# A change to a kernel

A Trainium2 kernel in raw Bass. Each change is traced through the code before it is run; then its result is given, and at the end why.

## The inputs

From the reference program:

~~~python
D_MODEL = 2048
BATCH = 1
SEQ = 256
DEPTH = 2
N_MIXERS = 4
N_REPEAT = max(DEPTH // N_MIXERS, 1)
BLK = 128
NEG = -1e30
EPS = 1e-6
F32 = jnp.float32
REL_BUCKETS = 32
REL_MAX_DIST = 2048
REL_HEADS = 32
MLA_HEADS = 16
MLA_Q_RANK = 512
MLA_KV_RANK = 512
MLA_NOPE = 128
MLA_ROPE = 64
MLA_V = 128
ROPE_THETA = 10000.0
SWA_Q_HEADS = 32
SWA_KV_HEADS = 4
SWA_HEAD_DIM = 64
SWA_WINDOW = 128
DIL_HEADS = 32
DIL_HEAD_DIM = 64
DIL_PAIRS = ((128, 1), (512, 4), (2048, 16))
FOX_HEADS = 16
FOX_HEAD_DIM = 128
D_FF = 5632
CONV_WIDTH = 3
kernel_name = 'hybrid_interleaved_mla_swa_dilated_fox'
_drawn_inputs = setup_inputs
def setup_inputs(seed: int = 0) -> dict:
    key = jax.random.key(seed)
    ks = iter(jax.random.split(key, 32))
    R, D = N_REPEAT, D_MODEL
    def w(shape, fan_in):
        return jax.random.normal(next(ks), shape, F32) * fan_in ** -0.5
    def gain(shape):
        return 1.0 + 0.02 * jax.random.normal(next(ks), shape, F32)
    def small(shape, scale):
        return scale * jax.random.normal(next(ks), shape, F32)
    x = jax.random.normal(next(ks), (BATCH, SEQ, D), F32)
    offset = jax.random.randint(next(ks), (BATCH, 1), 0, 1024, dtype=jnp.int32)
    positions = offset + jnp.arange(SEQ, dtype=jnp.int32)[None, :]
    swa_qkv = (SWA_Q_HEADS + 2 * SWA_KV_HEADS) * SWA_HEAD_DIM
    return {
        'x': x,
        'positions': positions,
        'rel_bias': small((REL_BUCKETS, REL_HEADS), 0.3),
        'norm_mix': gain((DEPTH, D)),
        'norm_ffn': gain((DEPTH, D)),
        'mla_w_in': w((R, D, MLA_Q_RANK + MLA_KV_RANK + MLA_ROPE), D),
        'mla_g_q': gain((R, MLA_Q_RANK)),
        'mla_g_kv': gain((R, MLA_KV_RANK)),
        'mla_w_qb': w((R, MLA_Q_RANK, MLA_HEADS * (MLA_NOPE + MLA_ROPE)), MLA_Q_RANK),
        'mla_w_kvb': w((R, MLA_KV_RANK, MLA_HEADS * (MLA_NOPE + MLA_V)), MLA_KV_RANK),
        'mla_w_o': w((R, MLA_HEADS * MLA_V, D), MLA_HEADS * MLA_V),
        'swa_w_qkv': w((R, D, swa_qkv), D),
        'swa_b_qkv': small((R, swa_qkv), 0.02),
        'swa_sinks': small((R, SWA_Q_HEADS), 0.5),
        'swa_w_o': w((R, SWA_Q_HEADS * SWA_HEAD_DIM, D), SWA_Q_HEADS * SWA_HEAD_DIM),
        'swa_b_o': small((R, D), 0.02),
        'dil_w_qkv': w((R, D, 3 * DIL_HEADS * DIL_HEAD_DIM), D),
        'dil_w_o': w((R, DIL_HEADS * DIL_HEAD_DIM, D), DIL_HEADS * DIL_HEAD_DIM),
        'fox_w_in': w((R, D, 3 * FOX_HEADS * FOX_HEAD_DIM + FOX_HEADS), D),
        'fox_b_f': 2.0 + small((R, FOX_HEADS), 0.5),
        'fox_w_o': w((R, FOX_HEADS * FOX_HEAD_DIM, D), FOX_HEADS * FOX_HEAD_DIM),
        'ffn_w_in': w((DEPTH, D, 2 * D_FF), D),
        'ffn_conv_w': w((DEPTH, CONV_WIDTH, 2 * D_FF), CONV_WIDTH),
        'ffn_conv_b': small((DEPTH, 2 * D_FF), 0.01),
        'ffn_w_out': w((DEPTH, D_FF, D), D_FF),
        'final_norm': gain((D,)),
    }
def setup_inputs(seed=0):
    import zlib
    import numpy as np
    out = dict(_drawn_inputs(seed))
    spreads = {}
    factors = {'norm_mix': 5.507,
     'norm_ffn': 2.704,
     'mla_g_q': 8.0,
     'mla_g_kv': 8.0,
     'swa_b_qkv': 3.205,
     'swa_sinks': 31.234,
     'swa_b_o': 24.264,
     'ffn_conv_b': 5.372,
     'final_norm': 7.424}
    for name, (base, spread) in spreads.items():
        noise = np.random.default_rng([zlib.crc32(name.encode()), seed]).standard_normal(out[name].shape)
        drawn = base * np.exp(spread * noise) if base else spread * noise
        out[name] = __import__('jax').numpy.asarray(drawn.astype(out[name].dtype))
    for name, factor in factors.items():
        out[name] = (out[name] * factor).astype(out[name].dtype)
    return out
~~~

## The kernel

This version passes the check below. Parts that the changes do not touch are left out, as marked.

~~~python
import math
from contextlib import ExitStack
import numpy as np
import concourse.bass as bass
from concourse import mybir
F32 = mybir.dt.float32
F32R = mybir.dt.float32r
I32 = mybir.dt.int32
ALU = mybir.AluOpType
ACT = mybir.ActivationFunctionType
P = 128
T = 256
# ... lines 13 to 24 left out
SLOTS = 4
# ... lines 26 to 28 left out
AHEAD_2 = 6
# ... lines 30 to 40 left out
        self.c0, self.n, self.g0, self.ng = chunk0, chunks, group0, groups
        self.c1, self.g1 = chunk0 + chunks, group0 + groups
def phases():
    out, c, g = {}, 0, 0
    for name, n, m in (("a_in", 18, 3), ("a_q", 16, 8), ("a_kv", 16, 8), ("a_out", 32, 4),
# ... lines 46 to 50 left out
PH, CHUNKS = phases()
XP = 8
OP0 = {"x": 0, "lat": 8, "a_out": 10, "f0_in": 14, "f0_out": 25, "b_out": 29, "f1_in": 33}
SQ0 = {"lat": 0, "a_out": 2, "f0_out": 6, "b_out": 10}
NORM_SQ = [None, 1, 2, 6, 10, 14]
UNITS_A, UNITS_B = HEADS_A // 2, HEADS_B // 2
Q_AHEAD = [2 * QCOLS if 2 * k + AHEAD_2 + 1 < 2 * UNITS_A else CH for k in range(UNITS_A)]
def b_count(g):
    first = g.c if g.i is None else g.c + g.k
    n = g + 1 - sum(PH[p].ng for p in ("a_q", "a_out", "f0_out", "b_out") if first > PH[p].g0)
# ... lines 61 to 69 left out
class Lin:
    def __init__(self, c, k=0, i=None):
        self.c, self.k, self.i = c, k, i
    def __add__(self, d):
        return Lin(self.c + d, self.k, self.i)
    def __sub__(self, d):
        return self + (-d)
    def times(self, m):
        return Lin(self.c * m, self.k * m, self.i)
    def over(self, d):
        assert self.i is None or self.k % d == 0
        return Lin(self.c // d, self.k // d, self.i)
    def mod(self, d):
        assert self.i is None or self.k % d == 0
        return self.c % d
    @property
    def v(self):
        return self.c if self.i is None else self.i * self.k + self.c
def sl(n, size):
    return slice(n.v, n.v + size) if n.i is None else bass.ds(n.v, size)
# ... lines 90 to 95 left out
        self.eng, self.sem, self.n, self.at = eng, sem, 0, None
# ... lines 97 to 100 left out
    def sync(self):
        self.eng.wait_ge(self.sem, Lin(self.n, *(self.at or ())).v)
# ... lines 103 to 110 left out
        self.n, self.at = n0 + (end - start) * per, None
def build(nc, xt, x_rows, final_gain, positions, rel_bias, params, weights, swa_b_v, swa_sinks, c_ident, c_invf, c_mask,
# ... lines 113 to 117 left out
        at = top[0]
# ... lines 119 to 140 left out
    eps = new("eps", [P, 1])
# ... lines 142 to 146 left out
    fence = new("fence", [P, 12])
# ... lines 148 to 160 left out
    q_low = place("q_low", [P, 2, T], F32R, ra + 15360)
# ... lines 162 to 177 left out
    q_halves = [place(f"q_halves{k}", [P, 4, 2, T], F32R, r_o + 24576 * k) for k in range(2)]
# ... lines 179 to 199 left out
    with ctx:
# ... lines 201 to 228 left out
        chunk_used = sem("chunk_used")
# ... lines 230 to 238 left out
        pool_done = sem("pool_done")
# ... lines 240 to 256 left out
        rope_low_made = sem("rope_low_made")
        rope_lo = sem("rope_lo")
# ... lines 259 to 281 left out
        def _(sp):
            def x_tiles(q):
                sp.dma_start(h[:, 2 * q:2 * q + 2, :], xt[:, 2 * q * T:2 * (q + 1) * T]).then_inc(x_in[q], 16)
            def load(n, cols=CH):
                s = n.mod(SLOTS)
                if n.i is not None or n.c >= SLOTS:
                    sp.wait_ge(lo_ready, (n - (SLOTS - 1)).v)
                sp.dma_start(raw[s][:, 0:cols], weights[sl(n.times(P), P), 0:cols]).then_inc(raw_full[s], 16)
# ... lines 290 to 326 left out
        def _(pe):
# ... lines 328 to 358 left out
            def banks_of(g):
                if g.i is not None or g.c >= 2:
# ... lines 361 to 410 left out
            def q_group(k):
                b0 = 3 * (k + 1).mod(2)
                pe.wait_ge(banks_free, (k + (ph.g0 - 1)).v)
                for c in range(2):
                    n = k.times(2) + (ph.c0 + c)
# ... lines 416 to 494 left out
            def scores_a(u, bank):
# ... lines 496 to 498 left out
                pe.wait_ge(rope_lo, u // 2 + 1)
# ... lines 500 to 504 left out
                for hh in range(2):
                    for q0, keys, o in blocks:
                        for k in range(2):
                            z = mm(ps[:, bank + hh, o:o + keys], q_halves[u // 4][:, u % 4, hh, q0:q0 + P], k_halves[:, k, 0:keys],
# ... lines 509 to 525 left out
            def groups(ph, op, kts, first_wait, norm=None, rs_cols=False, start=0, end=None):
                per = kts // 2
                turns = (ph.n // (2 * per)) if end is None else end
                def body(i, first=False):
                    for gi in range(2):
                        g = Lin(ph.g0 + gi, 2, i)
                        if first and gi == 1 and norm is not None:
                            pe.wait_ge(norm_root_taken, norm + 1)
                        b0 = banks_of(g)
                        for c in range(start if first and gi == 0 else 0, per):
# ... lines 536 to 539 left out
                            if first and gi == 0 and c == 4 and norm is not None:
# ... lines 541 to 548 left out
            attention(0, UNITS_A, scores_a, values_a, attention_banks(PH["a_out"]), PH["a_kv"],
                      lambda: kv_chunk(Lin(PH["a_kv"].g1 - 1), Lin(PH["a_kv"].c1 - 1), 1), early_chunk(PH["a_out"], 1, 0))
            groups(PH["a_out"], op_att, KT, att_wait(0), start=EARLY)
            groups(PH["f0_in"], op_in, KT, op_wait(OP0["a_out"]), norm=3)
# ... lines 553 to 679 left out
        def _(act):
            f = nc.scalar.activation
            def split(n, cols=CH):
                if n.i is None and n.c >= CHUNKS:
                    return
                s = n.mod(SLOTS)
                act.wait_ge(raw_full[s], (n.over(SLOTS).times(16) + 16).v)
                if n.i is not None or n.c >= SLOTS:
                    act.wait_ge(chunk_used, (n - (SLOTS - 1)).v)
                f(w_hi[s][:, 0:cols], raw[s][:, 0:cols], ACT.Copy).then_inc(hi_ready, 1)
            def b_half(g, last_chunk, tiles=4):
                act.wait_ge(chunk_used, (last_chunk + 1).v)
                if g.i is not None or g.c >= 1:
                    act.wait_ge(banks_free, g.v)
                b0 = 4 * g.mod(2)
                f(half_b[:, 0:tiles, :], ps[:, b0:b0 + tiles, T:2 * T], ACT.Copy).then_inc(b_copied, 1)
            def op_high(k, dst):
                act.wait_ge(operand_in_cv, (k - (OP0["lat"] - 1)).v)
                f(dst, cv[:, :, :], ACT.Copy).then_inc(operand_hi, 1)
# ... lines 699 to 701 left out
            def norm_root(norm, dst, bank, width, cols=None):
                act.wait_ge(norm_sum, norm + 1)
                act.wait_ge(const_set, 1)
                z = f(dst, ps[:, bank, 0:T], ACT.Sqrt, bias=eps[:, 0:1], scale=1.0 / width)
                if cols is not None:
                    z = f(rs_col[:, cols:cols + 2], ps[:, bank, T:T + 2], ACT.Sqrt, bias=eps[:, 0:1], scale=1.0 / width)
                z.then_inc(norm_root_taken, 1)
            act.dma_start(par[:, 0:P], params[:, 0:P]).then_inc(par_in, 16)
            act.wait_ge(const_set, 1)
            f(rs_col[:, 0:1], eps[:, 0:1], ACT.Sqrt)
            act.wait_ge(par_in, 16)
            def x_high(m):
                return f(op_in[:, m, 0, :], h[:, m, :], ACT.Copy, scale=par[:, PC_MIX + m:PC_MIX + m + 1])
            for q in range(SLOTS):
                act.wait_ge(x_in[q], 16)
                x_high(2 * q).then_inc(first_x_hi, 1)
                act.wait_ge(first_raw[q], 16)
                f(w_hi[q][:, 0:COLS], raw[q][:, 0:COLS], ACT.Copy).then_inc(first_hi, 1)
                x_high(2 * q + 1).then_inc(operand_hi, 1)
                act.wait_ge(raw_full[q], 16)
                f(w_hi[q][:, COLS:CH], raw[q][:, COLS:CH], ACT.Copy).then_inc(hi_ready, 1)
            for q in range(SLOTS, XP):
                act.wait_ge(x_in[q], 16)
                x_high(2 * q)
                x_high(2 * q + 1).then_inc(operand_hi, 1)
                split(Lin(q))
            ph = PH["a_in"]
            for c in range(AHEAD, ph.n + AHEAD_2):
                split(Lin(c), CH if c < ph.n else 2 * QCOLS)
                if c in (12, 13):
                    half = c - 12
                    act.wait_ge(x_rows_in[half], 2 * 16)
                    f(x_tok[:, half, :], x_tok[:, half, :], ACT.Square, accum_out=rs_col[:, 4 + half:5 + half]).then_inc(x_rms, 1)
                if c == 13:
                    act.wait_ge(x_rms, 2)
                    f(rs_col[:, 0:2], rs_col[:, 4:6], ACT.Sqrt, bias=eps[:, 0:1], scale=1.0 / D).then_inc(x_rms, 1)
                if c == 16:
                    act.wait_ge(norm_sum, 1)
                    f(inv_rms[:, :], ps[:, 3, 0:T], ACT.Copy).then_inc(norm_root_taken, 1)
                    latent_root(1, rsq[:, :], 2, scale=(NOPE + ROPE) ** -0.5)
                if c == 19:
                    act.wait_ge(angle_ready, 1)
                    f(sin[:, :], sin[:, :], ACT.Sin)
                    f(cos[:, :], cos[:, :], ACT.Sin).then_inc(trig_ready, 1)
                if c == 11:
                    b_half(Lin(0), Lin(7))
                if c == 17:
                    b_half(Lin(1), Lin(15))
                    op_high(Lin(OP0["lat"]), op_lat[:, 0:4, 0, :])
                if c == 20:
                    b_half(Lin(2), Lin(17), tiles=1)
                if c == 21:
                    act.wait_ge(bias_row_product, 1)
                    f(brow[:, :], ps[0:HEADS_B, 6, 0:384], ACT.Copy).then_inc(brow_ready, 1)
            ph = PH["a_q"]
            def q_group(k, cols):
                act.wait_ge(chunk_used, (k.times(2) + (ph.c0 + 2)).v)
                b0 = 3 * (k + 1).mod(2)
                f(q_nope[:, sl(k.times(2), 2), :], ps[:, b0, :].rearrange("p (m t) -> p m t", m=2),
                  ACT.Copy).then_inc(q_ready, 1)
                act.wait_ge(banks_free, (k + ph.g0).v)
                f(q_rope[:, sl(k, 1), :], ps[:, b0 + 1, 0:T], ACT.Copy).then_inc(banks_free, 1)
                for c in range(2):
                    split(k.times(2) + (ph.c0 + AHEAD_2 + c), cols)
                    if c == 0 and k.c == 5:
                        op_high(Lin(OP0["lat"] + 1), op_lat[:, 4:8, 0, :])
            for k in range(UNITS_A):
                q_group(Lin(k), Q_AHEAD[k])
                if k == 2:
                    latent_root(2, rsk[:, :], 7)
            ph = PH["a_kv"]
            def kv_group(k, between=None):
                g = k + ph.g0
                b0 = 4 * g.mod(2)
# ... lines 776 to 807 stand in the diff
                    act.wait_ge(maxima_done, (u + u0 + 1).v)
                    for hh in range(2):
                        for q, cols in ((0, slice(0, P)), (1, slice(P, 384))):
                            k = 2 * hh + q
                            z = f(scores_sb[:, p, hh, cols], scores_sb[:, p, hh, cols], ACT.Exp,
                                  bias=neg_max[:, p, k:k + 1], accum_out=exp_sums[:, p, k:k + 1])
                    z.then_inc(exps_done, 1)
                def pt_copy(u):
                    act.wait_ge(probs_transposed, (u + u0 + 1).v)
                    if u.i is not None or u.c >= 2:
                        act.wait_ge(outputs_done, (u + u0 - 1).v)
                    f(probs_t[u.mod(2)][:, :, :], ps[:, banks[1]:banks[1] + 2, 0:384],
                      ACT.Copy).then_inc(probs_t_copied, 1)
                def o_high(u):
                    act.wait_ge(outputs_done, (u + u0 + 1).v)
                    out_high(u).then_inc(outputs_hi, 1)
                def step(u, ahead=True):
                    if u.i is not None or u.c >= 2:
                        o_high(u - 2)
                    if ahead:
                        exps(u + 1)
                    pt_copy(u)
                exps(Lin(0))
# ... lines 831 to 836 stand in the diff
                step(Lin(units - 1), ahead=False)
                split(Lin(PH["a_out"].c0 + SLOTS))
                o_high(Lin(units - 2))
                o_high(Lin(units - 1))
            banks = attention_banks(PH["a_out"])
            attention(0, UNITS_A, banks, lambda: kv_group(Lin(7)),
                      lambda u, o=banks[2]: f(op_att[:, sl(u.times(2), 2), 0, :],
                                  ps[:, o + u.mod(2), :].rearrange("p (m t) -> p m t", m=2), ACT.Copy))
            for c in range(SLOTS + 1, AHEAD):
                split(Lin(PH["a_out"].c0 + c))
            def residual(ph, kts, k0, second=False):
                per = kts // 2
                def body(i, t=0):
                    for j in range(2 * per):
                        split(Lin(ph.c0 + AHEAD + j + 2 * per * t, 2 * per, i))
                        gi, at = divmod(j, per)
                        if at == per - 3 and k0 is not None:
                            op_high(Lin(k0 + gi + 2 * t, 2, i), op_in[:, sl(Lin(4 * gi + 8 * t, 8, i), 4), 0, :])
                if second:
                    body(None, 1)
                else:
                    repeat(act, 0, 2, body)
            def ffn_in(ph, layer, k0):
                def body(i):
                    for j in range(16):
                        split(Lin(ph.c0 + AHEAD + j, 16, i))
                        if j in (3, 11):
                            gi = j // 8
                            b_half(Lin(ph.g0 + gi, 2, i), Lin(ph.c0 + 8 * gi + 7, 16, i))
                        if j == 8:
                            act.wait_ge(conv_ready, Lin(FFN_TURNS * layer + 1, 1, i).v)
                            f(cg[:, :, :], cg[:, :, :], ACT.Silu).then_inc(silu_ready, 1)
                        if j == 14:
                            op_high(Lin(k0, 1, i), op_ffn[layer][:, sl(Lin(0, 4, i), 4), 0, :])
                repeat(act, 0, FFN_TURNS, body)
            act.wait_ge(bias_out, 16)
            act.wait_ge(par_in, 16)
            residual(PH["a_out"], KT, OP0["a_out"])
            norm_root(3, inv_rms[:, :], 4 - 4 * (PH["f0_in"].g0 % 2), D)
            ffn_in(PH["f0_in"], 0, OP0["f0_in"])
            residual(PH["f0_out"], FT, OP0["f0_out"])
            norm_root(4, inv_rms[:, :], 4 - 4 * (PH["b_in"].g0 % 2), D, cols=2)
            ph = PH["b_in"]
            for j in range(SLOTS):
                split(Lin(ph.c0 + AHEAD + j))
            b_half(Lin(ph.g0), Lin(ph.c0 + 7), tiles=2)
            def both_halves(dst, kv):
                for d in range(2):
                    z = f(dst[64 * d:64 * d + 64, :], cv[64 * (kv % 2):64 * (kv % 2) + 64, kv // 2, :], ACT.Copy)
                z.then_inc(k_both_ready, 1)
            for n in range(Q0 - 4, Q0):
                split(Lin(n))
            act.wait_ge(k_ready, 1)
            for kv in range(KV_B):
                both_halves(k_both[:, kv, :], kv)
            for n in range(Q0, Q0 + 6):
                split(Lin(n))
            def exps_b(u):
                p = u % 2
                act.wait_ge(maxima_done, UNITS_A + u + 1)
                for hh in range(2):
                    for q, cols in ((0, slice(0, 129)), (1, slice(129, 386))):
                        k = 2 * hh + q
                        z = f(scores_b[:, p, hh, cols], scores_b[:, p, hh, cols], ACT.Exp,
                              bias=neg_max[:, p, k:k + 1], accum_out=exp_sums[:, p, k:k + 1])
                z.then_inc(exps_done, 1)
            def pt_copy_b(u):
                act.wait_ge(probs_transposed, UNITS_A + u + 1)
                if u >= 2:
                    act.wait_ge(outputs_done, UNITS_A + u - 1)
                f(probs_tb[u % 2][:, :, :], ps[:, 2:4, 0:384], ACT.Copy).then_inc(probs_t_copied, 1)
            def o_high_b(u):
                act.wait_ge(outputs_done, UNITS_A + u + 1)
                f(op_att[:, u, 0, :], ps[:, 2, 0:T], ACT.Copy).then_inc(outputs_hi, 1)
# ... lines 911 to 934 left out
            def scale_rows(half):
                act.wait_ge(y_rs_ready, half + 1)
                for q in range(2):
                    cols = slice(q * COLS, (q + 1) * COLS)
                    f(yt[:, half, cols], yt[:, half, cols], ACT.Copy, scale=y_rs[:, half:half + 1]).then_inc(y_act, 1)
# ... lines 940 to 959 left out
        def _(dve):
            v = nc.vector
            done = Steps(dve, dve_done)
            def split(n, cols=CH):
                if n.i is None and n.c >= CHUNKS:
                    return
                s = n.mod(SLOTS)
                dve.wait_ge(hi_ready, (n + 1).v)
                v.tensor_tensor(w_lo[s][:, 0:cols], raw[s][:, 0:cols], w_hi[s][:, 0:cols].bitcast(F32),
                                ALU.subtract).then_inc(lo_ready, 1)
# ... lines 970 to 973 left out
            def gains(k, src, gain, tiles=4):
                if k.i is not None or k.c >= 1:
# ... lines 976 to 1055 left out
            def scaled(g, tiles, dst, r):
                sum_banks(g, tiles, dst).then_inc(banks_free, 1)
                dve.wait_ge(banks_free, (g + 1).v)
                done(v.tensor_tensor(dst, dst, spread(r[:, :], tiles), ALU.mult))
                done.sync()
            def latent(g, r, gain):
                dve.wait_ge(operand_lo, OP0["lat"] + g)
                dve.wait_ge(banks_free, g + 1)
                for j in range(4):
                    z = v.scalar_tensor_tensor(cv[:, j, :], cg[:, j, :], col(Lin(gain + j)), r[:, :], ALU.mult, ALU.mult)
                z.then_inc(operand_in_cv, 1)
            ph = PH["a_in"]
            for c in range(AHEAD, ph.n + AHEAD_2):
                split(Lin(c), CH if c < ph.n else 2 * QCOLS)
                if c == 11:
                    sum_banks(Lin(0), 4, cg[:, :, :]).then_inc(banks_free, 1)
                if c == 12:
                    positions_as_floats()
                if c == 13:
                    row_diagonals()
                if c == 14:
                    angles()
                if c == 15:
                    reduced_angles()
                if c == 18:
                    bounded_angles()
                if c == 16:
                    inverse(1, [rsq[:, :]])
                    latent(0, rsq, PC_GQ)
                if c == 17:
                    dve.wait_ge(operand_in_cv, 1)
                    sum_banks(Lin(1), 4, cg[:, :, :]).then_inc(banks_free, 1)
                    operand(Lin(OP0["lat"]), op_lat, Lin(0))
                if c == 19:
                    sum_banks(Lin(2), 1, xk[:, :]).then_inc(banks_free, 1)
                    dve.wait_ge(banks_free, 3)
                    v.tensor_tensor(xk[:, :], xk[:, :], inv_rms[:, :], ALU.mult).then_inc(k_rope_ready, 1)
            dve.wait_ge(k_rope_ready, 1)
            dve.wait_ge(trig_ready, 1)
            ph = PH["a_q"]
            def rope(x, dst, tiles):
                done(v.tensor_tensor(xc[:, 0, 0:tiles, :], x, spread(cos[:, :], tiles), ALU.mult))
                v.scalar_tensor_tensor(xc[0:64, 1, 0:tiles, :], x[64:128], -1.0, spread(sin[64:128, :], tiles),
                                       ALU.mult, ALU.mult)
                done(v.tensor_tensor(xc[64:128, 1, 0:tiles, :], x[0:64], spread(sin[0:64, :], tiles), ALU.mult))
                done.sync()
                return v.tensor_tensor(dst, xc[:, 0, 0:tiles, :], xc[:, 1, 0:tiles, :], ALU.add)
            def rope_q(pair):
                dve.wait_ge(banks_free, ph_q.g0 + 2 * pair + 2)
                q = q_rope[:, 2 * pair:2 * pair + 2, :]
                rope(q, q, 2).then_inc(q_rope_ready, 1)
                dve.wait_ge(q_rope_ready, pair + 1)
            ph_q = PH["a_q"]
            def q_group(k, cols):
                for c in range(2):
                    split(k.times(2) + (ph.c0 + AHEAD_2 + c), cols)
                if k.c == 2:
                    rope(xk[:, :].rearrange("p (o t) -> p o t", o=1), k_rope[:, :].rearrange("p (o t) -> p o t", o=1),
                         1).then_inc(k_turned, 1)
                    dve.wait_ge(k_turned, 1)
                if k.c == 6:
                    rope_q(0)
            for k in range(UNITS_A):
                q_group(Lin(k), Q_AHEAD[k])
                if k == 3:
                    inverse(2, [rsk[:, :]])
                if k == 4:
                    latent(1, rsk, PC_GKV)
                if k == 5:
                    operand(Lin(OP0["lat"] + 1), op_lat, Lin(4))
            ph = PH["a_kv"]
# ... lines 1127 to 1139 stand in the diff
                    dve.wait_ge(rope_lo, pair)
                v.tensor_tensor(q_low[:, :, :], q_rope[:, 2 * pair:2 * pair + 2, :],
                                q_halves[pair // 2][:, 2 * (pair % 2):2 * (pair % 2) + 2, 0, :].bitcast(F32),
                                ALU.subtract).then_inc(rope_low_made, 1)
            dve.wait_ge(k_hi, 1)
# ... lines 1145 to 1153 stand in the diff
                    dve.wait_ge(scores_done, (u + u0 + 1).v)
                    if u.i is not None or u.c >= 2:
                        dve.wait_ge(probs_ready, (u + u0 - 1).v)
                    v.memset(fence[:, p:p + 1], 0.0)
                    for hh in range(2):
                        for q, cols in ((0, slice(0, P)), (1, slice(P, 384))):
                            k = 2 * hh + q
                            done(v.tensor_tensor_reduce(out=scores_sb[:, p, hh, cols], in0=ps[:, bank + hh, cols],
                                                        in1=masked(p, hh, q), scale=1.0, scalar=-3.0e38,
                                                        op0=ALU.add, op1=ALU.max, accum_out=ri[:, p, k:k + 1]))
                    done.sync()
                    v.tensor_scalar(neg_max[:, p, :], ri[:, p, :], -1.0, None, ALU.mult).then_inc(maxima_done, 1)
                def normal(u):
                    p = u.mod(2)
                    dve.wait_ge(exps_done, (u + u0 + 1).v)
                    done(v.reciprocal(ri[:, p, :], exp_sums[:, p, :]))
                    done.sync()
                    if u.i is not None or u.c >= 2:
                        dve.wait_ge(probs_transposed, (u + u0 - 1).v)
                    for hh in range(2):
                        for q, cols in ((0, slice(0, P)), (1, slice(P, 384))):
                            k = 2 * hh + q
                            z = v.tensor_scalar(probs[p][:, hh, cols], scores_sb[:, p, hh, cols], ri[:, p, k:k + 1],
                                                None, ALU.mult)
                    z.then_inc(probs_ready, 1)
                def low(u):
                    dve.wait_ge(outputs_hi, (u + u0 + 1).v)
                    out_low(u).then_inc(outputs_lo, 1)
                def step(u, ahead=True):
                    if ahead:
                        maxes(u + 1)
                    normal(u)
                    if u.i is not None or u.c >= 2:
                        low(u - 2)
                maxes(Lin(0))
                inputs_end()
# ... lines 1190 to 1195 stand in the diff
                split(Lin(PH["a_out"].c0 + SLOTS))
                low(Lin(units - 2))
                low(Lin(units - 1))
            dve.wait_ge(mask_in, 16)
            banks = attention_banks(PH["a_out"])
            attention(0, UNITS_A, banks, 10, lambda p, hh, q: mask[:, 0:P] if q == 0 else mask[:, P:384],
                      lambda: kv_group(Lin(7)),
                      lambda u, o=banks[2]: v.tensor_tensor(op_att[:, sl(u.times(2), 2), 1, :],
                                                ps[:, o + u.mod(2), :].rearrange("p (m t) -> p m t", m=2),
                                                op_att[:, sl(u.times(2), 2), 0, :].bitcast(F32), ALU.subtract))
            for c in range(SLOTS + 1, AHEAD):
                split(Lin(PH["a_out"].c0 + c))
            def add_residual(g, tile0, last_chunk, bias):
                dve.wait_ge(chunk_used, (last_chunk + 1).v)
                dve.wait_ge(banks_free, g.v)
                b0 = 4 * g.mod(2)
                hh = h[:, sl(tile0, 4), :]
                if bias is None:
                    z = v.tensor_tensor(hh, hh, ps[:, b0:b0 + 4, 0:T], ALU.add)
                else:
                    for m in range(4):
                        hm = h[:, sl(tile0 + m, 1), :]
                        z = v.scalar_tensor_tensor(hm, ps[:, b0 + m, 0:T], col(bias + m), hm, ALU.add, ALU.add)
                done(z)
                done.sync()
                v.tensor_tensor(hh, hh, ps[:, b0:b0 + 4, T:2 * T], ALU.add).then_inc(banks_free, 1)
                dve.wait_ge(banks_free, (g + 1).v)
            def residual(ph, kts, k0, gain, bias=None, second=False):
                per = kts // 2
                turns = ph.n // (2 * per)
                def body(i, t=0):
                    for j in range(2 * per):
                        split(Lin(ph.c0 + AHEAD + j + 2 * per * t, 2 * per, i))
                        gi, at = divmod(j, per)
                        tile0 = Lin(4 * gi + 8 * t, 8, i)
                        if at == per - 5:
                            add_residual(Lin(ph.g0 + gi + 2 * t, 2, i), tile0,
                                         Lin(ph.c0 + (gi + 1) * per - 1 + 2 * per * t, 2 * per, i),
                                         None if bias is None else Lin(bias + 4 * gi + 8 * t, 8, i))
                        if at == per - 4 and k0 is not None:
                            gains(Lin(k0 + gi + 2 * t, 2, i), lambda m: h[:, sl(tile0 + m, 1), :],
                                  Lin(gain + 4 * gi + 8 * t, 8, i))
                        if at == per - 2 and k0 is not None:
                            operand(Lin(k0 + gi + 2 * t, 2, i), op_in, tile0)
                if second:
                    body(None, 1)
                else:
                    done.loop(0, turns, 2, body)
            def conv(layer, dst, tile0):
                w = PC_CONVW + layer * 3 * CT
                for m in range(4):
                    done(v.tensor_scalar(dst[:, m, :], up[:, m, 2:T + 2], col(tile0 + (w + 2 * CT + m)),
                                         col(tile0 + (PC_CONVB + layer * CT + m)), ALU.mult, ALU.add))
                done.sync()
                for tap in (1, 0):
                    for m in range(4):
                        z = v.scalar_tensor_tensor(dst[:, m, :], up[:, m, tap:T + tap], col(tile0 + (w + tap * CT + m)),
                                                   dst[:, m, :], ALU.mult, ALU.add)
                        if tap:
                            done(z)
                    if tap:
                        done.sync()
                return z
            def ffn_in(ph, layer, k0):
                def body(i):
                    for j in range(16):
                        split(Lin(ph.c0 + AHEAD + j, 16, i))
                        gi = j // 8
                        if j in (3, 11):
                            g = Lin(ph.g0 + gi, 2, i)
# ... lines 1266 to 1281 left out
            residual(PH["a_out"], KT, OP0["a_out"], PC_FFN)
            inverse(3, [inv_rms[:, :]])
            dve.wait_ge(operand_lo, OP0["a_out"] + 4)
# ... lines 1285 to 1429 left out
            for g in range(4):
                for c in range(FT // 2):
                    split(Lin(ph.c0 + AHEAD + FT // 2 * g + c))
                    if g < 2 and c in (3, 6):
                        dve.wait_ge(chunk_used, PH["f1_in"].c1)
                        turn_blocks(2 * g + c // 6)
                    if c == 17 and g < 3:
                        dve.wait_ge(h_rows_in[g], 2 * 16)
                        dve.wait_ge(chunk_used, ph.c0 + FT // 2 * (g + 1))
                        add_rows(g, 0)
                        add_rows(g, 1)
                    if c == 19 and g < 3:
                        if g == 0:
                            dve.wait_ge(gain_row_in, 16)
                        gain_rows(g, 0)
                        gain_rows(g, 1)
                    if g == 3 and c == 2:
                        dve.wait_ge(y_squared, 6)
                        done(v.tensor_tensor(y_rest[:, :], y_sums[:, 0, :], y_sums[:, 1, :], ALU.add))
                        done.sync()
                        done(v.tensor_tensor(y_rest[:, :], y_rest[:, :], y_sums[:, 2, :], ALU.add))
                        done.sync()
                        v.tensor_scalar(y_rest[:, :], y_rest[:, :], EPS, None, ALU.add).then_inc(y_rest_ready, 1)
            for half in range(2):
                if half == 0:
                    dve.wait_ge(h_rows_in[3], 2 * 16)
                    dve.wait_ge(first_rows, 1)
                else:
                    dve.wait_ge(chunk_used, CHUNKS)
                add_rows(3, half)
                gain_rows(3, half)
                inverse_rms(half)
                dve.wait_ge(y_gained, 7 + half)
                dve.wait_ge(y_rs_ready, half + 1)
                for q in range(2, 4):
                    cols = slice(q * COLS, (q + 1) * COLS)
                    v.tensor_scalar(yt[:, half, cols], yt[:, half, cols], y_rs[:, half:half + 1], None,
                                    ALU.mult).then_inc(y_dve, 1)
        @block.gpsimd
        def _(pool):
            g_ = nc.gpsimd
            done = Steps(pool, pool_done)
            g_.memset(ones[:, :], 1.0).then_inc(ones_set, 1)
            g_.memset(eps[:, 0:1], EPS)
            g_.memset(sqa[:, :], 0.0)
            g_.memset(sqb[:, :], 0.0).then_inc(const_set, 1)
            def squares(src, tmp, acc, more=None):
                done(g_.tensor_tensor(tmp, src, src, ALU.mult))
                done.sync()
                for j in range(4):
                    z = g_.tensor_tensor(acc[:, :], acc[:, :], tmp[:, j, :], ALU.add)
                    if j < 3 or more is not None:
                        done(z)
                        done.sync()
                if more is not None:
                    pool.wait_ge(x_diag, 1)
                    z = g_.tensor_tensor(acc[:, :], acc[:, :], more[:, :], ALU.add)
                z.then_inc(squares_added, 1)
            pool.wait_ge(const_set, 1)
            pool.wait_ge(rope_in, 4 * 16)
            g_.memset(relb[BUCKETS:BUCKETS + 1, :], 1.0).then_inc(brow_ready, 1)
            pool.wait_ge(brow_ready, 1)
            for g in range(2):
                pool.wait_ge(banks_free, g + 1)
                if g == 1:
                    pool.wait_ge(k_rope_ready, 1)
                acc = (sqa, sqb)[g]
                squares(cg[:, :, :], up[:, :, 0:T], acc, diag_eps)
                pool.wait_ge(squares_added, 1 + g)
            pool.wait_ge(norm_sum, 3)
# ... lines 1500 to 1505 stand in the diff
                                              [list(brow[:, :].ap[0]), [0, P], [1, 384]])).then_inc(bias_out, 16)
            def residual_squares(ph, sq0):
                def body(i):
                    for gi in range(2):
                        pool.wait_ge(banks_free, Lin(ph.g0 + gi + 1, 2, i).v)
                        squares(h[:, sl(Lin(4 * gi, 8, i), 4), :], cg[:, :, :], sqa)
                        pool.wait_ge(squares_added, Lin(sq0 + gi + 1, 2, i).v)
                done.loop(0, 2, 8, body)
            residual_squares(PH["a_out"], SQ0["a_out"])
            pool.wait_ge(norm_sum, 4)
            done(g_.memset(sqa[:, :], 0.0))
            g_.memset(up[:, :, 0:2], 0.0).then_inc(const_set, 1)
            done.sync()
            residual_squares(PH["f0_out"], SQ0["f0_out"])
            pool.wait_ge(norm_sum, 5)
            done(g_.memset(sqa[:, :], 0.0))
            done.sync()
            pool.wait_ge(chunk_used, PH["f0_out"].c1)
            pool.wait_ge(bias_out, 16)
            pool.dma_start(sinkc[:, :], bass.AP(swa_sinks.tensor, 0, [[0, P], [1, HEADS_B]])).then_inc(sinks_in, 16)
            pool.dma_start(bvrow, bass.AP(swa_b_v.tensor, 0, [[0, P], [1, T]])).then_inc(sinks_in, 16)
            for k in range(4):
                pool.wait_ge(chunk_used, PH["b_in"].c0 + 6 * k)
                heads = bass.AP(bias_dram.tensor, P - 1 + 8 * k * P * 384, [[383, P], [P * 384, 8], [1, T]])
                pool.dma_start(win_bias[:, 8 * k:8 * k + 8, :], heads).then_inc(win_bias_in[k], 16)
            residual_squares(PH["b_out"], SQ0["b_out"])
            pool.wait_ge(chunk_used, PH["f1_in"].c1)
            pool.dma_start(gain_row[:, :], bass.AP(final_gain.tensor, 0, [[0, P], [1, D]])).then_inc(gain_row_in, 16)
            for g in range(4):
                pool.wait_ge(blocks_turned, g + 1)
                for b in range(4):
                    rows = bass.AP(h_dram.tensor, 4 * g * T * P + 32 * b, [[P, 32], [32 * P, 4 * T // 32], [1, 32]])
                    pool.dma_start(rows, h_blocks[g % 2][32 * b:32 * b + 32, :]).then_inc(h_written[g], 16)
                pool.wait_ge(h_written[g], 4 * 16)
                for half in range(2):
                    rows = bass.AP(h_dram.tensor, (4 * g * T + half * P) * P, [[P, P], [T * P, 4], [1, P]])
                    pool.dma_start(h[:, 4 * g:4 * g + 4, half * P:(half + 1) * P], rows).then_inc(h_rows_in[g], 16)
def tables():
    ident = np.eye(P, dtype=np.float32)
    half = ROPE // 2
    invf = (np.float32(THETA) ** (-np.arange(half, dtype=np.float32) / half)).astype(np.float32)
    invf = np.tile(invf, P // half).reshape(P, 1)
    tri = np.where(np.arange(P)[None, :] <= np.arange(P)[:, None], 0.0, NEG).astype(np.float32)
    mask = np.concatenate([tri, np.zeros((P, P), np.float32), tri], axis=1)
    dist = 255 - np.arange(384)
    n = np.clip(dist, 0, WINDOW - 1)
    exact = BUCKETS // 2
    big = exact + (np.log(np.maximum(n, 1) / exact) / math.log(MAX_DIST / exact) * (BUCKETS - exact)).astype(np.int32)
    bucket = np.where(n < exact, n, np.minimum(big, BUCKETS - 1))
    valid = (dist >= 0) & (dist <= WINDOW - 1)
    onehot = np.zeros((BUCKETS + 1, 384), np.float32)
    onehot[bucket[valid], np.nonzero(valid)[0]] = 1.0
    onehot[BUCKETS, ~valid] = NEG
    return {"c_ident": ident, "c_invf": invf, "c_mask": mask, "c_onehot": onehot}
def kernel(**inputs):
    import concourse.bacc as bacc
    from concourse.bass_utils import run_bass_kernel_spmd as run
    nc = bacc.Bacc("TRN2", target_bir_lowering=False, num_devices=1)
    at = lambda name, *shape: np.asarray(inputs[name]).reshape(shape)
    rows = lambda *names: np.concatenate([at(n, -1, P) for n in names])
    params = np.zeros((PC_END, P), np.float32)
    params[0:PC_END0] = rows("norm_mix", "norm_ffn", "final_norm", "mla_g_q", "mla_g_kv", "swa_b_qkv", "swa_b_o")
    params[PC_CONVW:] = rows("ffn_conv_w", "ffn_conv_b")
    stream = np.zeros((CHUNKS, P, CH), np.float32)
    def fill(chunk, w, cols, width=COLS):
        kts = w.shape[0] // P
        per = CH // COLS if width != 2 * ROPE else CH // width
        n = kts // per
        for j, col in enumerate(cols):
            block = w[:, col:col + width].reshape(n, per, P, width).transpose(0, 2, 1, 3).reshape(n, P, per * width)
# ... lines 1576 to 1589 left out
    fill(PH["a_out"].c0, at("mla_w_o", HEADS_A * VDIM, D), blocks(0, 4))
# ... lines 1591 to 1619 left out
~~~

## The check

Each version is built for the chip and then run in the instruction-level simulator with its race detector on. The run must end, and the outputs must be finite and agree with the reference within bounds. A version can fail by a data race, a semaphore race, a deadlock, NaN or inf, wrong values, a read of memory that it has not written, or a refusal by the build. The simulator fills memory that was never written with NaN and refuses most reads of bytes that still belong to an earlier tile. The race detector takes semaphore waits and drains, with what follows from them, as order. Queue order serves between TensorE's matmuls and transposes, except in the row-tile case below; on another engine it does not order a compute instruction's write after an earlier compute instruction's read, whatever the distance. It also counts as data races, when nothing orders them, two engines on one PSUM bank and 32-partition quadrant, reads included; two matmuls from different row tiles of one tiling mode into one bank and quadrant; and two Pool instructions in which different Q7 cores both read or both write the same 16 partitions, the cores being counted from each operand's start partition. A wait on an engine's compute instruction covers its earlier compute instructions. Most reads of SBUF or PSUM bytes last written under another tensor's name are refused, padding included.

## Change 1, to the kernel above

~~~diff
--- before.py
+++ after.py
@@ -776,32 +776,25 @@
                 act.wait_ge(chunk_used, (k.times(2) + (ph.c0 + 2)).v)
                 f(v_mla[:, :, sl(k.times(T), T)], ps[:, b0 + 2:b0 + 4, 0:T], ACT.Copy).then_inc(v_ready, 1)
                 b_half(g, k.times(2) + (ph.c0 + 1), tiles=2)
+                if 1 <= k.c < 7:
+                    split(k.times(2) + (ph.c0 + AHEAD_2 - 1))
                 if between is not None:
                     between()
                 if k.c < 7:
-                    for c in range(2):
-                        split(k.times(2) + (ph.c0 + AHEAD_2 + c))
+                    split(k.times(2) + (ph.c0 + AHEAD_2))
             def rope_high(pair):
                 act.wait_ge(q_rope_ready, pair + 1)
                 a = q_rope[:, 2 * pair:2 * pair + 2, :]
                 twice = bass.AP(a.tensor, a.offset, [list(a.ap[0]), [T, 2], [0, 2], [1, T]])
                 f(q_halves[pair // 2][:, 2 * (pair % 2):2 * (pair % 2) + 2, :, :], twice, ACT.Copy).then_inc(rope_hi, 1)
-            def rope_shift(pair):
-                act.wait_ge(rope_low_made, pair + 1)
-                for r0 in range(0, P, 32):
-                    hh = r0 // 32 % 2
-                    to = r0 + 32 - 64 * hh
-                    z = f(q_halves[pair // 2][to:to + 32, 2 * (pair % 2):2 * (pair % 2) + 2, hh, :],
-                          q_low[r0:r0 + 32, :, :].bitcast(F32), ACT.Copy)
-                z.then_inc(rope_lo, 1)
             act.wait_ge(k_turned, 1)
             f(k_halves[:, 0, :], k_rope[:, :], ACT.Copy).then_inc(k_hi, 1)
             rope_high(0)
             for pair in range(4):
-                kv_group(Lin(2 * pair), None if pair == 0 else lambda: rope_shift(pair - 1))
+                kv_group(Lin(2 * pair))
                 if pair < 3:
                     kv_group(Lin(2 * pair + 1), lambda: rope_high(pair + 1))
-            rope_shift(3)
+            f(fence[:, 8:9], eps[:, 0:1], ACT.Exp)
             def attention(u0, units, banks, inputs_end, out_high):
                 def exps(u):
                     p = u.mod(2)
@@ -831,6 +824,7 @@
                 inputs_end()
                 step(Lin(0))
                 step(Lin(1))
+                split(Lin(PH["a_out"].c0 + SLOTS - 1))
                 repeat(act, 1, units // 2 - 2, lambda i: [step(Lin(k, 2, i)) for k in range(2)])
                 for k in range(4, 1, -1):
                     step(Lin(units - k))
@@ -1127,13 +1121,14 @@
             def kv_group(k, early=None, between=None):
                 g = k + ph.g0
                 sum_banks(g, 2, k_nope[:, sl(k.times(2), 2), :]).then_inc(banks_free, 1)
+                if 1 <= k.c < 7:
+                    split(k.times(2) + (ph.c0 + AHEAD_2 - 1))
                 if early is not None:
                     early()
                 if k.c < 7:
                     split(k.times(2) + (ph.c0 + AHEAD_2))
-                    if between is not None:
-                        between()
-                    split(k.times(2) + (ph.c0 + AHEAD_2 + 1))
+                if between is not None:
+                    between()
             def rope_low(pair):
                 dve.wait_ge(rope_hi, pair + 1)
                 if pair >= 1:
@@ -1145,9 +1140,11 @@
             v.tensor_tensor(k_halves[:, 1, :], k_rope[:, :], k_halves[:, 0, :].bitcast(F32),
                             ALU.subtract).then_inc(k_lo, 1)
             for pair in range(4):
-                kv_group(Lin(2 * pair), None if pair == 3 else lambda: rope_q(pair + 1), lambda: rope_low(pair))
                 if pair < 3:
+                    kv_group(Lin(2 * pair), lambda: rope_q(pair + 1), lambda: rope_low(pair))
                     kv_group(Lin(2 * pair + 1))
+                else:
+                    kv_group(Lin(2 * pair), lambda: rope_low(pair))
             def attention(u0, units, banks, loop_steps, masked, inputs_end, out_low):
                 def maxes(u):
                     p, bank = u.mod(2), banks[0] + 2 * u.mod(2)
@@ -1190,6 +1187,7 @@
                 normal(Lin(0))
                 maxes(Lin(1))
                 step(Lin(1))
+                split(Lin(PH["a_out"].c0 + SLOTS - 1))
                 done.loop(1, units // 2 - 1, loop_steps, lambda i: [step(Lin(k, 2, i)) for k in range(2)])
                 step(Lin(units - 2))
                 step(Lin(units - 1), ahead=False)
@@ -1500,6 +1498,14 @@
             pool.wait_ge(chunk_used, PH["a_in"].c1)
             done(g_.memset(sqa[:, :], 0.0))
             pool.dma_start(mask[:, :], c_mask).then_inc(mask_in, 16)
+            for pair in range(4):
+                pool.wait_ge(rope_low_made, pair + 1)
+                for r0 in range(0, P, 32):
+                    hh = r0 // 32 % 2
+                    to = r0 + 32 - 64 * hh
+                    z = g_.tensor_copy(q_halves[pair // 2][to:to + 32, 2 * (pair % 2):2 * (pair % 2) + 2, hh, :],
+                                       q_low[r0:r0 + 32, :, :])
+                z.then_inc(rope_lo, 1)
             pool.wait_ge(brow_ready, 2)
             pool.wait_ge(v_ready, PH["a_kv"].ng - 1)
             pool.dma_start(bias_dram, bass.AP(brow[:, :].tensor, brow[:, :].offset,
~~~

### Trace

1. The hunks in order.
- ACT `kv_group`: one weight `split` moves ahead of `between` and is renumbered; touches `raw`, `w_hi`, `raw_full`, `chunk_used`, `hi_ready`.
- ACT: `rope_shift` is removed with its wait on `rope_low_made` and its increment of `rope_lo`; an `Exp` from `eps` into `fence[:, 8:9]` is added.
- ACT `attention`: `split(a_out.c0 + SLOTS - 1)` added after `step(Lin(1))`.
- DVE `kv_group`: the same split reordering; `between` runs last; touches `w_lo`, `lo_ready`.
- DVE pair loop: `rope_low(3)` becomes `early` of group 6.
- DVE `attention`: the same added split.
- Pool: four trips of four `tensor_copy` from `q_low` to `q_halves`, waiting on `rope_low_made`, incrementing `rope_lo`.

2. Chunk numbers. From `phases`: `a_in` 0 to 17, `a_q` 18 to 33, `a_kv` 34 to 49, `a_out` from 50. With `AHEAD_2 = 6` the old `kv_group` k split 40+2k and 41+2k for k = 0 to 6, that is 40 to 53, then 54 at the end of `attention`. New: k=0 splits 40; k=1 splits 41, 42; k=3 splits 45, 46; k=6 splits 51, 52; k=7 none. The added line splits 50+4-1 = 53, and 54 follows. Is a chunk lost, doubled or out of order? ACT and DVE both run 40 to 54 once each, so `hi_ready >= n+1` still names chunk n.

3. Can the deferred splits block? ACT `kv_group(k)` begins with `chunk_used >= 36+2k`, which needs chunks up to 35+2k split. For k=1 that is 37, split during `a_q`. For k=3 it is 41, split in k=1. For k=7 it is 49, split in k=5. The split of 39+2k waits `chunk_used >= 36+2k`, already waited at the top; 40+2k waits for 37+2k as before. Split 53 waits `chunk_used >= 50` and `raw_full[1]`; its load waits `lo_ready >= 50`, given by DVE in group 5. ACT's group 7 has already waited for 50. The early `a_out` chunks that TensorE takes inside attention depend on `EARLY`, which is left out. No cycle shows in the printed lines.

4. The `rope_lo` chain through Pool. DVE `rope_low(pair)` waits `rope_hi >= pair+1` and, from pair 1, `rope_lo >= pair`, then writes `q_low` and raises `rope_low_made` to pair+1. Pool waits for that value, copies, raises `rope_lo` to pair+1. TensorE waits `rope_lo >= u // 2 + 1`: 1 for u=0, 4 for u=7. Pool reaches the loop after `norm_sum >= 3` and `chunk_used >= 18`; the passing ACT code already needs the second latent norm in `a_q` (`latent_root(2, ...)` at k == 2), before any `rope_low`. The later Pool waits `brow_ready >= 2` and `v_ready >= 7` feed nothing in the chain. For pair 3: ACT `rope_high(3)` sits in group 5 behind `q_rope_ready >= 4`, given by DVE in group 4; DVE `rope_low(3)` in group 6 waits `rope_hi >= 4` and `rope_lo >= 3`. Each counter has one incrementing engine and steps by one, so every wait has a single meeting increment.

5. Cross-engine order on the buffers. Pool's write into `q_halves` follows ACT's `rope_high` write and DVE's read of half 0, both through `rope_low_made`. DVE's next write of `q_low` follows Pool's reads through `dve.wait_ge(rope_lo, pair)`, since a wait on the last copy covers the earlier three. ACT `rope_high(pair+1)` writes other columns than Pool's pair. With `rope_shift` gone, ACT no longer waits on `rope_low_made`; the ACT accesses printed after it name neither `q_low` nor the rope columns of that pair.

6. Operand legality. Both operands are SBUF, placed as `F32R`, so Pool needs no PSUM. Each spans 32 partitions from 0, 32, 64 or 96. The dropped `.bitcast(F32)` makes it an `F32R` to `F32R` copy; whether Pool accepts that dtype, or an output start that differs from the input start, the Trainium skill does not say. That stays a possible refusal, not a finding.

7. The four Pool copies by hand, `to = r0 + 32 - 64*hh`:
- r0=0, hh=0: reads `q_low` 0–31, writes `q_halves` 32–63, half 0.
- r0=32, hh=1: reads 32–63, writes 0–31, half 1.
- r0=64, hh=0: reads 64–95, writes 96–127, half 0.
- r0=96, hh=1: reads 96–127, writes 64–95, half 1.
No wait stands between them; only the last carries `then_inc(rope_lo, 1)`. Within a trip the four read different 16-partition groups and write different ones, and no bytes overlap. With cores counted from each operand's start, every copy uses the first two cores: core 0 on the operand's first 16 partitions, core 1 on the next 16. No two copies inside one trip share partitions on the same side.

8. Across trips. Trip p+1 repeats the same partition ranges with the same starts, so the same core meets the same partitions. It is also ordered: `rope_low_made >= p+2` follows DVE's wait on `rope_lo >= p+1`, which follows all four copies of trip p.

9. Neighbours on the Pool queue. Just ahead stands `done(g_.memset(sqa[:, :], 0.0))` with no `done.sync()` printed before the new loop. The memset writes all 128 partitions from start 0: core 2 writes 32–47, core 0 writes 0–15. The first copy writes 32–63 counted from its own start, so core 0 writes 32–47. The Trainium skill, GPSIMD Engine Reference, warns that consecutive Pool instructions are no barrier between the cores. Does `rope_low_made >= 1` cover the memset? That increment follows DVE's waits on `rope_hi`, `k_turned`, `banks_free` and `hi_ready`. The memset signals only `pool_done`, and the `mask` DMA after it signals `mask_in`, which DVE waits on only before `attention`, after `rope_low(0)`. Pool's earlier work is closed by `squares_added >= 2`, but the memset comes after that wait. No printed line orders the memset before the copy. So two unordered Pool instructions have different cores (2 and 0) writing partitions 32–47. The check's rule is worded by partitions, not bytes, which makes this a counted race although `sqa` and `q_halves` are different tensors. The third and fourth copies give the same pattern on 96–111 and 64–79. Behind the loop, `residual_squares` waits on `banks_free` of `a_out`, which follows TensorE's wait on `rope_lo >= 4`, so that side is closed.

10. The added `Exp`. It reads `eps`, ordered by `act.wait_ge(const_set, 1)`, giving about 1.0. It writes column 8 of the 12 in `fence`; the printed DVE memsets write columns 0 and 1. Any other use of `fence` would be in left-out lines.

11. Weighing. Chunk counts, semaphore values and the cross-engine order on `q_low` and `q_halves` close. A refusal of the `F32R` or partition-shifted Pool copy would come first but rests on nothing printed. The unsynchronised `sqa` memset against the first shifted copy of pair 0 holds on every schedule, provided the rule is applied by partition group as worded; applied only to overlapping bytes, the version would pass. The forecast is a data race on Pool at the first `tensor_copy`.

Verdict before the run: it fails with a data race (chance of passing: 33 in 100).

### Result

The version failed with a data race.

~~~text
RaceCondition: Serialization hazard (Pool instruction with Q7 core 2 writing SBUF partitions 32-47 then Pool instruction with Q7 core 0 writing SBUF partitions 32-47): the earlier instruction is Pool instruction #23 and engine Pool is only synchronized with Pool instructions through #22 when the current instruction issues; two Q7 cores both reading, or both writing, the same 16 SBUF partitions at the same time can corrupt data and hang the Pool engine (seen on trn2 hardware). Make the Pool engine wait for the earlier instruction's completion before it issues the current one.
Earlier instruction:
I-12148 :  PL Memset wait:S[chunk_used]>=18 out=[dt.float32@sqa_71_set:[[256, 128], [1, 256]]] mode=Const constant=0  update:S[pool_done]++1
Current instruction:
I-12151 :  PL TensorCopy wait:S[rope_low_made]>=1 out=[dt.float32r@q_halves0_109_set+65536:[[2048, 32], [512, 2], [1, 256]]] in=[dt.float32r@q_low_93_set:[[512, 32], [1, 512]]] 
~~~

## Trying a fix

Step 9 of the trace found this fault: #23 is the `sqa` memset, whose core 2 writes partitions 32-47, and the current `TensorCopy` writes 32-47 by core 0, with Pool synchronized only through #22. The repair has to supply a Pool wait on `pool_done` before the copies that change 1 added.

~~~diff
--- before.py
+++ after.py
@@ -1499,4 +1499,5 @@
             done(g_.memset(sqa[:, :], 0.0))
             pool.dma_start(mask[:, :], c_mask).then_inc(mask_in, 16)
+            done.sync()
             for pair in range(4):
                 pool.wait_ge(rope_low_made, pair + 1)
~~~

`done.sync()` waits for the count that the memset itself raises, so all four shifted copies of every trip start after it, and the wait cannot block. No count changes. Within a trip the copies share no 16-partition group on one side, and trips are ordered through `rope_lo`. What remains is a second fault in left-out lines: storage shared with `q_low`, another use of `fence` column 8, or a chunk that TensorE takes early. That weighs less than the closed chains. Chance of passing: 82 in 100.

The patched version passed the check.

The run confirms that one `done.sync()` after the mask DMA lets the version pass the whole check; it was not run on a chip. The patch cures the fault: Pool waits for the memset's own completion on `pool_done`. It gives up only the overlap of that memset with the first copy, and all of change 1 stays. The two later printed `sqa` memsets already have a `done.sync()` before the next squares, and the first one is covered by `pool.wait_ge(const_set, 1)`.

## Why change 1 failed

The rule comes from the check: different Q7 cores writing the same 16 partitions need a wait between them, whatever the bytes.

The memset also stands in the kernel before the change. There the next Pool compute instruction printed came in `residual_squares`, behind `banks_free` of `a_out`, and no shifted Pool write followed it.

The message says that such an overlap can corrupt data and hang the Pool engine, as seen on trn2. Here the copy still waits for `rope_low_made >= 1`, so whether the memset would be unfinished by then on a chip is not shown. The Trainium skill, GPSIMD Engine Reference, confirms that consecutive Pool instructions are no barrier.

The trace in hindsight. Step 9 decided it. The recounts in steps 2 and 7 hold: splits 40 to 54 once each, and targets 32, 0, 96 and 64.

The result settles step 11's doubt: the rule goes by partition group, not by overlapping bytes. The run of the patched version settles step 6's doubt for the build and simulator, since it keeps the shifted `F32R` Pool copies.

Step 3 left `EARLY` open, being in left-out lines, and step 10 left open whether `fence` has other uses there. The patched version keeps the deferred splits and the added `Exp` and passes, so neither hid a fault that the check finds. It also has no wait between the four copies of a trip, which bears out step 7's clearance of them among themselves.

To carry over. When a compute instruction is added to Pool or moved onto it, check every Pool compute instruction, earlier or later, that no wait orders against it, even on another tensor. Count cores from each operand's start partition and see whether a different core writes the same 16 partitions that the other instruction writes, or reads the same 16 that it reads.
